# A change to a kernel

A Trainium2 kernel in Tile. Each change is traced through the code before it is run; then its result is given, and at the end why.

## The inputs

From the reference program:

~~~python
D_MODEL = 1024
BATCH = 1
SEQ = 1024
DEPTH = 2
N_MIXERS = 2
N_HEADS = 16
HEAD_DIM = D_MODEL // N_HEADS
CONV_WIDTH = 3
BRANCHES = ((128, 1), (512, 4), (2048, 16))
NUM_BUCKETS = 32
MAX_DISTANCE = 2048
D_FF = ((8 * D_MODEL // 3 + 255) // 256) * 256
EPS = 1e-6
NEG_INF = -1e30
kernel_name = "hybrid_shortconv_dilated_attn_swiglu"
_drawn_inputs = setup_inputs
def setup_inputs(seed: int = 0) -> dict:
    key = jax.random.key(seed)
    ks = jax.random.split(key, 14)
    n_conv = (DEPTH + 1) // 2
    n_attn = DEPTH // 2
    f32 = jnp.float32
    nrm = lambda k, shape, scale: jax.random.normal(k, shape, f32) * scale
    return {
        "x": nrm(ks[0], (BATCH, SEQ, D_MODEL), 1.0),
        "mix_norm": 1.0 + nrm(ks[1], (DEPTH, D_MODEL), 0.05),
        "ffn_norm": 1.0 + nrm(ks[2], (DEPTH, D_MODEL), 0.05),
        "final_norm": 1.0 + nrm(ks[3], (D_MODEL,), 0.05),
        "conv_w_in": nrm(ks[4], (n_conv, D_MODEL, 3 * D_MODEL), D_MODEL ** -0.5),
        "conv_kernel": nrm(ks[5], (n_conv, CONV_WIDTH, D_MODEL), CONV_WIDTH ** -0.5),
        "conv_w_out": nrm(ks[6], (n_conv, D_MODEL, D_MODEL), D_MODEL ** -0.5),
        "attn_w_qkv": nrm(ks[7], (n_attn, D_MODEL, 3 * D_MODEL), D_MODEL ** -0.5),
        "attn_w_out": nrm(ks[8], (n_attn, D_MODEL, D_MODEL), D_MODEL ** -0.5),
        "rel_bias": nrm(ks[9], (NUM_BUCKETS, N_HEADS), 0.2),
        "ffn_w_gate": nrm(ks[10], (DEPTH, D_MODEL, D_FF), D_MODEL ** -0.5),
        "ffn_w_up": nrm(ks[11], (DEPTH, D_MODEL, D_FF), D_MODEL ** -0.5),
        "ffn_w_down": nrm(ks[12], (DEPTH, D_FF, D_MODEL), D_FF ** -0.5),
    }
def setup_inputs(seed=0):
    import zlib
    import numpy as np
    out = dict(_drawn_inputs(seed))
    spreads = {}
    factors = {'rel_bias': 3.245}
    for name, (base, spread) in spreads.items():
        noise = np.random.default_rng([zlib.crc32(name.encode()), seed]).standard_normal(out[name].shape)
        drawn = base * np.exp(spread * noise) if base else spread * noise
        out[name] = __import__('jax').numpy.asarray(drawn.astype(out[name].dtype))
    for name, factor in factors.items():
        out[name] = (out[name] * factor).astype(out[name].dtype)
    return out
~~~

## The kernel

This version passes the check below. Parts that the changes do not touch are left out, as marked.

~~~python
import math
from contextlib import ExitStack
import numpy as np
import concourse.bass as bass
import concourse.tile as tile
from concourse import bass_isa, mybir
from concourse._compat import with_exitstack
F32 = mybir.dt.float32
F32R = mybir.dt.float32r
AF = mybir.ActivationFunctionType
ALU = mybir.AluOpType
PSUM = bass.MemoryType.PSUM
DRAM = bass.MemoryType.DRAM
S = 1024
D = 1024
DF = 2816
H = 16
KT = D // 128
FT = DF // 128
HALF = 512
NPAIR = H // 2
EPS = 1e-6
NEG = -1e30
# ... lines 24 to 29 stand in the diff
L1 = 15 * A1 + 16
L2 = 3 * A2 + 64
G0 = N1
G3 = G0 + N2
NG = G3 + 64
def t5_bucket(dist):
    exact = NBUCKET // 2
    df = np.maximum(dist, 1).astype(np.float32)
    large = exact + (np.log(df / np.float32(exact)) / np.float32(math.log(MAXDIST / exact))
                     * np.float32(NBUCKET - exact)).astype(np.int32)
    return np.where(dist < exact, dist, np.minimum(large, NBUCKET - 1))
def bucket_rows():
    oh = np.zeros((NBUCKET + 1, NG), np.float32)
    def put(col, steps, dilation, ok):
        oh[t5_bucket(np.array(steps * dilation))[()] if ok else NBUCKET, col] = 1.0
    for f in range(N1):
        e, a = f // A1 - 15, f % A1 - 7
        d = 16 * a + e
        put(N1 - 1 - f, d, 1, 0 <= d <= 128)
    for f in range(N2):
        e, a = f // A2 - 3, f % A2 - 31
        d = 4 * a + e
        put(G0 + N2 - 1 - f, d, 4, 0 <= d <= 128)
    for a in range(64):
        put(G3 + 63 - a, a, 16, True)
    return oh
def view(t, off, dims):
    return bass.AP(tensor=t.tensor, offset=t.offset + off, ap=[t.ap[0]] + [list(d) for d in dims])
@with_exitstack
def trunk(ctx: ExitStack, tc: tile.TileContext, x, gains_in, cwi, ck, cwo, wqkv, wo, relb,
          wg, wu, wd, oneh, ident, out):
    nc = tc.nc
    consts = ctx.enter_context(tc.tile_pool(name="consts", bufs=1))
    pages = ctx.enter_context(tc.tile_pool(name="pages", bufs=1))
    psum = ctx.enter_context(tc.tile_pool(name="psum", bufs=8, space=PSUM))
# ... lines 65 to 141 stand in the diff
        for i, k in enumerate(ks):
# ... lines 143 to 159 stand in the diff
    class Norm:
# ... lines 161 to 254 stand in the diff
        nc.vector.memset(rel, NEG)
        nc.gpsimd.dma_start(rel[:NBUCKET], relb)
        t = [page("t0"), page("t1")]
        for c0, c1 in ((0, 512), (512, G0), (G0, G0 + 512), (G0 + 512, NG)):
            w, g = c1 - c0, int(c0 >= G0)
            oh = half_page("oh")
            nc.gpsimd.dma_start(oh[:NBUCKET + 1, :w], oneh[:, c0:c0 + w])
            b = bank()
            nc.tensor.matmul(b[:H, :w], rel, oh[:NBUCKET + 1, :w], start=True, stop=True)
            nc.vector.tensor_copy(t[g][:H, c0 - g * G0:c1 - g * G0], b[:H, :w])
        c0 = N2 - 1 - (3 * A2 + 31 + 63)
        b2, b3 = t[1][:H, c0:c0 + 64], t[1][:H, N2:N2 + 64]
        d, m = half_page("d"), half_page("m")
        d, m = d[:H, :64], m[:H, :64]
        nc.vector.tensor_tensor(out=m, in0=b2, in1=b3, op=ALU.max)
        nc.vector.tensor_tensor(out=d, in0=b2, in1=b3, op=ALU.min)
        nc.vector.tensor_tensor(out=d, in0=d, in1=m, op=ALU.subtract)
        nc.scalar.activation(d, d, AF.Exp)
        nc.scalar.activation(d, d, AF.Ln, bias=1.0)
        nc.vector.tensor_tensor(out=b2, in0=m, in1=d, op=ALU.add)
        nc.gpsimd.dma_start(tables[:, 0:G0], t[0][:H, :G0])
        nc.gpsimd.dma_start(tables[:, G0:G3], t[1][:H, :N2])
    def load_bias(h):
        t = scope["pool"].tile([128, L1 + L2], F32, name="bias", tag="bias", bufs=2)
        base = tables.offset + h * G3
        for r4 in range(4):
            nc.sync.dma_start(t[32 * r4:32 * r4 + 32, 0:L1],
                              bass.AP(tensor=tables.tensor, offset=base + A1 * r4, ap=[[4 * A1, 4], [1, 8], [1, L1]]))
# ... lines 283 to 293 stand in the diff
        in_class = lambda t, off=0: view(t, off, [[32, 4], [128, 4], [1, 32]])
        def class_dst(t, h):
            return view(t, h * HALF, [[128, 4], [32, 4], [1, 32]])
        def to_blocks(dst, src):
            for h in range(2):
                nc.gpsimd.tensor_copy(view(dst, h * HALF, [[128, 4], [8, 16], [1, 8]]),
# ... lines 300 to 312 stand in the diff
                        nc.vector.tensor_tensor(out=class_dst(VT[p], h), in0=in_class(b),
                                                in1=in_class(norm.rstd, h * HALF), op=ALU.mult)
                        if h == 1:
                            VB[p] = page("vb")
                            to_blocks(VB[p], VT[p])
                    elif part == 1:
                        if h == 0:
                            KS[p] = page("ka", F32R), page("kb", F32R)
                        ka, kb = KS[p]
                        t = half_page("kf")
                        nc.vector.tensor_tensor(out=class_dst(t, 0), in0=in_class(b),
                                                in1=in_class(norm.rstd, h * HALF), op=ALU.mult)
                        nc.scalar.activation(ka[0:64, s], t[0:64], AF.Copy)
                        nc.scalar.activation(kb[64:128, s], t[64:128], AF.Copy)
                        nc.vector.tensor_tensor(out=ka[64:128, s], in0=t[0:64], in1=ka[0:64, s], op=ALU.subtract)
                        nc.vector.tensor_tensor(out=kb[0:64, s], in0=t[64:128], in1=kb[64:128, s], op=ALU.subtract)
                        if h == 1:
                            KB[p] = page("kba", F32R), page("kbb", F32R)
                            to_blocks(KB[p][0], ka)
                            to_blocks(KB[p][1], kb)
                    else:
                        if h == 0:
                            QS[p] = page("qa", F32R), page("qb", F32R)
                            QLO[p] = page("ql", F32R)
                        qa, qb = QS[p]
                        t = half_page("qf")
                        nc.vector.scalar_tensor_tensor(t, b, 0.125, norm.rstd[:, s], op0=ALU.mult, op1=ALU.mult)
                        for d in (0, 64):
                            nc.scalar.activation(qa[d:d + 64, s], t[0:64], AF.Copy)
                            nc.scalar.activation(qb[d:d + 64, s], t[64:128], AF.Copy)
                        nc.vector.tensor_tensor(out=QLO[p][0:64, s], in0=t[0:64], in1=qa[0:64, s], op=ALU.subtract)
                        nc.vector.tensor_tensor(out=QLO[p][64:128, s], in0=t[64:128], in1=qb[64:128, s], op=ALU.subtract)
                    yield
        def transposes(p):
            v, vb = VT.pop(p), VB.pop(p)
            for g in range(4):
                b = bank()
                for i in range(4):
                    u = 4 * g + i
                    src = (vb if u < 8 else v)[:, u % 8 * 128:u % 8 * 128 + 128]
                    nc.tensor.transpose(b[:, i * 128:(i + 1) * 128], src, eye)
                for a in range(2):
                    nc.scalar.activation(vx[:, 4 * g:4 * g + 4, 128 * a:128 * a + 64],
                                         view(b, 64 * a, [[128, 4], [1, 64]]), AF.Copy)
                yield
        def scores(p, a, st):
            ks, qs = KS[p][a], QS[p][a]
            part = slice(64 * a, 64 * a + 64)
            kb, q2 = KB[p][a], QLO[p][part]
            bias = st["bias"]
            lf, lh, ld, lp = page("lf"), half_page("lh"), page("ld"), page("lp")
            st.update(lf=lf, lh=lh, ld=ld, lp=lp)
            def mm(o, k, u, qoff, qdims):
                k = k[:, u * 128:u * 128 + 128]
                nc.tensor.matmul(o, k, view(qs, qoff, qdims), start=True, stop=False)
                nc.tensor.matmul(o, k[part], view(q2, qoff, qdims), start=False, stop=True)
            kd = [[128, 4], [1, 32]]
            for c in range(2):
                b = bank()
                for i in range(2):
                    r4 = 2 * c + i
                    mm(b[:, 256 * i:256 * i + 256], ks, r4, r4 * 32, [[512, 2], [128, 4], [1, 32]])
                for ih in range(2):
                    nc.vector.tensor_tensor(out=view(lf, ih * HALF + 64 * c, [[128, 4], [32, 2], [1, 32]]),
                                            in0=view(b, 128 * ih, [[32, 4], [256, 2], [1, 32]]),
                                            in1=view(bias, L1 + L2 - 1 - 32 * ih, [[-A2, 4], [0, 2], [-1, 32]]),
                                            op=ALU.add)
                yield
            b = bank()
            for r4 in range(4):
                mm(b[:, 128 * r4:128 * r4 + 128], ks, 4 + r4, HALF + r4 * 32, kd)
            nc.vector.tensor_tensor(out=view(lh, 0, [[128, 4], [32, 4], [1, 32]]),
                                    in0=view(b, 0, [[32, 4], [128, 4], [1, 32]]),
                                    in1=view(bias, L1 + L2 - 1, [[-A2, 4], [0, 4], [-1, 32]]), op=ALU.add)
            m = page("m")
            st["m"] = m
            nc.vector.tensor_tensor(out=m[:, HALF:], in0=lf[:, HALF:], in1=lh, op=ALU.max)
            yield
            for j in range(0, 8, 2):
                b = bank()
                for i in range(2):
                    jj = j + i
                    if jj < 7:
                        mm(b[:, 256 * i:256 * i + 256], kb, jj,
                           blk(jj), [[blk(jj + 1) - blk(jj), 2], [32, 16], [1, 8]])
                    else:
                        mm(b[:, 256:384], kb, jj, blk(jj), [[32, 16], [1, 8]])
                nc.vector.tensor_tensor(out=view(ld, blk(j), [[32, 16], [8, 2], [1, 8]]),
                                        in0=view(b, 0, [[8, 16], [256, 2], [1, 8]]),
                                        in1=view(bias, L1 - 1, [[-A1, 16], [0, 2], [-1, 8]]), op=ALU.add)
                n = 2 if j < 6 else 1
                step = blk(j + 2) - blk(j + 1) if n == 2 else 8
                nc.vector.tensor_tensor(out=view(lp, blk(j + 1), [[32, 16], [step, n], [1, 8]]),
                                        in0=view(b, 128, [[8, 16], [256, n], [1, 8]]),
                                        in1=view(bias, L1 - 1 - 8, [[-A1, 16], [0, n], [-1, 8]]), op=ALU.add)
                if j == 2:
                    nc.vector.tensor_tensor(out=m[:, :HALF], in0=lf[:, :HALF], in1=ld[:, :HALF], op=ALU.max)
                    q = lambda t: view(t, 8, [[32, 16], [1, 24]])
                    nc.vector.tensor_tensor(out=q(m), in0=q(m), in1=q(lp), op=ALU.max)
                yield
            nc.vector.tensor_tensor(out=m[:, HALF:], in0=m[:, HALF:], in1=ld[:, HALF:], op=ALU.max)
            nc.vector.tensor_tensor(out=m[:, HALF:], in0=m[:, HALF:], in1=lp[:, HALF:], op=ALU.max)
            mb = page("mb")
            st["mb"] = mb
            nc.gpsimd.partition_all_reduce(mb, m, 128, bass_isa.ReduceOp.max)
            yield
        def softmax(st):
            lf, lh, ld, lp, mb = (st[n] for n in ("lf", "lh", "ld", "lp", "mb"))
            for dst, m in ((lf, mb), (lh, mb[:, HALF:]), (ld, mb),
                           (view(lp, 8, [[32, 16], [1, 24]]), view(mb, 8, [[32, 16], [1, 24]])),
                           (lp[:, HALF:], mb[:, HALF:])):
                nc.vector.tensor_tensor(out=dst, in0=dst, in1=m, op=ALU.subtract)
                nc.scalar.activation(dst, dst, AF.Exp)
                yield
        def values(p, a, st):
            lf, lh, ld, lp = (st[n] for n in ("lf", "lh", "ld", "lp"))
            acc = [bank(), bank()]
            kd = [[128, 4], [1, 32]]
            b1 = [[32, 16], [1, 8]]
            def mm(ih, off, dims, u, rhs, first=False, last=False):
                nc.tensor.matmul(view(acc[ih], off, dims), vx[:, u, 64 * a:64 * a + 128], rhs,
                                 start=first, stop=last)
            for ih in range(2):
                for r4 in range(4):
                    mm(ih, r4 * 32, kd, 8 + r4, view(lf, ih * HALF + r4 * 32, kd), first=r4 == 0)
                    if r4 % 2:
                        yield
            for r4 in range(4):
                mm(1, r4 * 32, kd, 12 + r4, view(lh, r4 * 32, kd))
                if r4 % 2:
                    yield
            for j in range(8):
                off = (j % 4) * 8
                mm(j // 4, off, b1, j, view(ld, blk(j), b1), last=False)
                if j:
                    mm(j // 4, off, b1, j - 1, view(lp, blk(j), b1), last=j % 4 == 3)
                yield
            o, z = st["o"], st["z"]
            n0 = slice(64 * a, 64 * a + 64)
            z0 = slice(64 - 64 * a, 128 - 64 * a)
            for ih in range(2):
                s = slice(ih * HALF, (ih + 1) * HALF)
                nc.scalar.activation(z[n0, s], acc[ih][z0], AF.Copy)
# ... lines 456 to 462 stand in the diff
            yield from softmax(st[0])
            yield "gap"
            yield from softmax(st[1])
            yield from values(p, 0, st[0])
            yield from values(p, 1, st[1])
            nc.vector.reciprocal(z, z)
            nc.vector.tensor_tensor(out=o, in0=o, in1=z, op=ALU.mult)
            nc.gpsimd.dma_start(odram[p], o)
        def merge(a, b, na, nb):
            ia = ib = 0
            da = db = False
            while not (da and db):
                if not da and (db or ia * nb <= ib * na):
                    da = next(a, StopIteration) is StopIteration
                    ia += 1
# ... lines 478 to 500 stand in the diff
            X[n] = None
        run(qkv(0, first=True))
        run(transposes(0))
        for p in range(NPAIR):
            if p < NPAIR - 1:
# ... lines 506 to 550 stand in the diff
        return w.reshape(k // 128, 128, n // 128, 128).transpose(2, 1, 0, 3).reshape(n // 128, 128, k)
    def cols(v):
        return v.reshape(-1, KT, 128).transpose(2, 0, 1)
    x = i["x"][0].T.reshape(D, 2, 32, 16).transpose(0, 1, 3, 2).reshape(KT, 128, S)
    gains = np.concatenate([i["mix_norm"], i["ffn_norm"], i["final_norm"][None]], 0)
    return dict(
        x=x, gains=cols(gains),
        conv_w_in=tiles(i["conv_w_in"][0]),
        conv_kernel=i["conv_kernel"][0].reshape(3, KT, 128).transpose(2, 1, 0),
        conv_w_out=tiles(i["conv_w_out"][0]),
        attn_w_qkv=tiles(i["attn_w_qkv"][0]), attn_w_out=tiles(i["attn_w_out"][0]),
        rel_bias=i["rel_bias"],
        ffn_w_gate=np.stack([tiles(w) for w in i["ffn_w_gate"]]),
        ffn_w_up=np.stack([tiles(w) for w in i["ffn_w_up"]]),
        ffn_w_down=np.stack([tiles(w) for w in i["ffn_w_down"]]),
        one_hot=bucket_rows(), identity=np.eye(128, dtype=np.float32),
    )
def kernel(**inputs):
    import concourse.bacc as bacc
    from concourse.bass_utils import run_bass_kernel_spmd
    nc = bacc.Bacc("TRN2", target_bir_lowering=False, num_devices=1)
    arrays, aps = {}, {}
    for name, a in layouts({k: np.asarray(v) for k, v in inputs.items()}).items():
        arrays[f"in_{name}"] = np.ascontiguousarray(a)
        aps[name] = nc.dram_tensor(f"in_{name}", a.shape, mybir.dt.from_np(a.dtype), kind="ExternalInput").ap()
    out = nc.dram_tensor("out_0", (KT, 128, S), F32, kind="ExternalOutput").ap()
    with tile.TileContext(nc) as tc:
        trunk(tc, aps["x"], aps["gains"], aps["conv_w_in"], aps["conv_kernel"],
# ... lines 579 to 582 left out
    return np.ascontiguousarray(got.reshape(D, 2, 16, 32).transpose(1, 3, 2, 0).reshape(1, S, D))
~~~

## The check

Each version is built for the chip and then run in the instruction-level simulator with its race detector on. The run must end, and the outputs must be finite and agree with the reference within bounds. A version can fail by a data race, a semaphore race, a deadlock, NaN or inf, wrong values, a read of memory that it has not written, or a refusal by the build. The simulator fills memory that was never written with NaN and refuses most reads of bytes that still belong to an earlier tile. Tile gives a tile its slot at its first write; tiles of one tag take their slots in the order in which the code first writes them, while other ready work may be reordered; a deadlock over slots is found when the kernel is built.

## Change 1, to the kernel above

~~~diff
--- before.py
+++ after.py
@@ -24,6 +24,7 @@
 NBUCKET = 32
 MAXDIST = 2048
 CHUNKS = (6, 6, 5, 5)
+PAGES = 43
 A1, E1 = 23, 31
 A2, E2 = 95, 7
 N1, N2 = A1 * E1, A2 * E2
@@ -65,77 +66,112 @@
     dram = ctx.enter_context(tc.tile_pool(name="dram", bufs=1, space=DRAM))
     ctx.enter_context(tc.manual_schedule())
     def page(name, dt=F32):
-        return pages.tile([128, 1024], dt, name=name, tag="page", bufs=45)
+        return pages.tile([128, 1024], dt, name=name, tag="page", bufs=PAGES)
     scope = {}
     def half_page(name, dt=F32):
         return scope["pool"].tile([128, 512], dt, name=name, tag="half", bufs=scope["halves"])
     def bank():
         return psum.tile([128, 512], F32, name="bank", tag="bank")
+    def half(h):
+        return slice(h * HALF, (h + 1) * HALF)
     gains = consts.tile([128, 5, KT], F32)
     taps = consts.tile([128, KT, 3], F32)
     ones = consts.tile([128, 128], F32)
     eye = consts.tile([128, 128], F32)
     eps = consts.tile([128, 1], F32)
     zcol = consts.tile([128, 2, 1], F32)
-    slabs = []
-    def slab(key, src):
-        slabs.append((key, src))
+    def split(src, dst=None):
+        w = src.shape[1]
+        if dst is None:
+            if w <= HALF:
+                t = page("w", F32R)
+                dst = t[:, :w], t[:, HALF:HALF + w]
+            else:
+                dst = page("w_hi", F32R)[:, :w], page("w_lo", F32R)[:, :w]
+        hi, lo = dst
+        nc.scalar.activation(hi, src, AF.Copy)
+        nc.vector.tensor_tensor(out=lo, in0=src, in1=hi, op=ALU.subtract)
+        return hi, lo
+    raw_src, raw_tile, raw_state = [], {}, [0]
+    ops, made, op_state = [], {}, [0, 0]
+    def load_raw(upto):
+        while raw_state[0] < min(upto + 1, len(raw_src)):
+            i = raw_state[0]
+            raw_tile[i] = page("raw")
+            nc.sync.dma_start(raw_tile[i][:, :raw_src[i].shape[1]], raw_src[i])
+            raw_state[0] += 1
+    def get_raw(i, ahead=2):
+        load_raw(i + ahead)
+        return raw_tile[i]
+    def ensure(upto):
+        while op_state[0] < min(upto + 1, len(ops)):
+            made[op_state[0]] = ops[op_state[0]][1]()
+            op_state[0] += 1
+    def take(key, ahead=1):
+        i = op_state[1]
+        assert ops[i][0] == key, (ops[i][0], key)
+        ensure(i + ahead)
+        op_state[1] += 1
+        return made.pop(i)
+    def add_slab(key, src):
+        i = len(raw_src)
+        raw_src.append(src)
+        ops.append((key, lambda: split(get_raw(i)[:, :src.shape[1]])))
+    def add_pair(u, src0, src1):
+        i = len(raw_src)
+        raw_src.extend((src0, src1))
+        t = {}
+        def combo(a, b, op):
+            c = half_page("combo")
+            nc.vector.tensor_tensor(out=c, in0=a, in1=b, op=op)
+            return c
+        a11 = lambda: get_raw(i)[:, :HALF]
+        a12 = lambda: get_raw(i)[:, HALF:]
+        a21 = lambda: get_raw(i + 1)[:, :HALF]
+        a22 = lambda: get_raw(i + 1)[:, HALF:]
+        def s2():
+            t["s1"] = combo(a21(), a22(), ALU.add)
+            t["s2"] = combo(t["s1"], a11(), ALU.subtract)
+            return split(t["s2"])
+        make = {
+            1: lambda: split(a11()), 2: lambda: split(a12()), 6: s2, 5: lambda: split(t.pop("s1")),
+            7: lambda: split(combo(a11(), a21(), ALU.subtract)), 4: lambda: split(a22()),
+            3: lambda: split(combo(a12(), t.pop("s2"), ALU.subtract)),
+        }
+        return {m: (("m", u, m), f) for m, f in make.items()}
     for j in range(KT):
         for part in (1, 2, 0):
-            slab(("ci", j, part), cwi[part * KT + j])
+            add_slab(("ci", j, part), cwi[part * KT + j])
         if j % 4 == 3:
             for n in range(KT):
-                slab(("co", j // 4, n), cwo[n][:, (j - 3) * 128:(j + 1) * 128])
+                add_slab(("co", j // 4, n), cwo[n][:, (j - 3) * 128:(j + 1) * 128])
+    def ffn_order():
+        order = [(0, 1), (0, 2), (1, 1), (1, 2)]
+        for u in range(FT):
+            order += [(u, 6), (u, 5), (u, 7)]
+            if 1 <= u < FT - 1:
+                order += [(u + 1, 1), (u + 1, 2)]
+            order += [(u, 4), (u, 3)]
+        return order
     def ffn_slabs(i):
+        units = []
+        for u in range(FT):
+            w = (wg, wu)[u % 2][i]
+            units.append(add_pair((i, u), w[u - u % 2], w[u - u % 2 + 1]))
+        ops.extend(units[u][m] for u, m in ffn_order())
         f0 = 0
         for c, nf in enumerate(CHUNKS):
-            for f in range(f0, f0 + nf):
-                slab(("g", i, f), wg[i, f])
-                slab(("u", i, f), wu[i, f])
             for n in range(KT):
-                slab(("d", i, c, n), wd[i, n][:, f0 * 128:(f0 + nf) * 128])
+                add_slab(("d", i, c, n), wd[i, n][:, f0 * 128:(f0 + nf) * 128])
             f0 += nf
     ffn_slabs(0)
     for p in range(NPAIR):
         for part in (2, 1, 0):
-            slab(("qkv", p, part), wqkv[part * KT + p])
+            add_slab(("qkv", p, part), wqkv[part * KT + p])
     for g in range(2):
         for n in range(KT):
-            slab(("ao", g, n), wo[n][:, g * 512:(g + 1) * 512])
+            add_slab(("ao", g, n), wo[n][:, g * 512:(g + 1) * 512])
     ffn_slabs(1)
-    raws, ready = {}, {}
-    state = {"raw": 0, "prep": 0, "use": 0}
-    AHEAD_RAW, AHEAD = 3, 1
-    def load_raw():
-        i = state["raw"]
-        if i >= len(slabs):
-            return
-        key, src = slabs[i]
-        raws[i] = page("raw")
-        nc.sync.dma_start(raws[i][:, :src.shape[1]], src)
-        state["raw"] += 1
-    def split(raw, w, name):
-        hi, lo = page(name + "_hi", F32R), page(name + "_lo", F32R)
-        nc.scalar.activation(hi[:, :w], raw[:, :w], AF.Copy)
-        nc.vector.tensor_tensor(out=lo[:, :w], in0=raw[:, :w], in1=hi[:, :w], op=ALU.subtract)
-        return hi, lo
-    def prep():
-        i = state["prep"]
-        if i >= len(slabs):
-            return
-        while state["raw"] <= min(i, len(slabs) - 1):
-            load_raw()
-        ready[i] = split(raws.pop(i), slabs[i][1].shape[1], "w")
-        state["prep"] += 1
-    def weights(key):
-        i = state["use"]
-        assert slabs[i][0] == key, (slabs[i][0], key)
-        while state["prep"] <= min(i + AHEAD, len(slabs) - 1):
-            prep()
-        while state["raw"] < min(i + AHEAD_RAW + 1, len(slabs)):
-            load_raw()
-        state["use"] += 1
-        return ready.pop(i)
     def product(w, ks, acts, banks):
         whi, wlo = w
         n = len(ks)
@@ -143,17 +179,24 @@
             ahi, alo = acts[k]
             a = slice(i * 128, (i + 1) * 128)
             first, last = i == 0, i == n - 1
-            for h in banks:
-                s = slice(h * HALF, (h + 1) * HALF)
-                nc.tensor.matmul(banks[h], whi[:, a], ahi[:, s], start=first, stop=False)
-                nc.tensor.matmul(banks[h], whi[:, a], alo[:, s], start=False, stop=False)
-                nc.tensor.matmul(banks[h], wlo[:, a], ahi[:, s], start=False, stop=last)
+            for (c0, c1), b in banks.items():
+                s = slice(c0, c1)
+                b = b[:, :c1 - c0]
+                nc.tensor.matmul(b, whi[:, a], ahi[:, s], start=first, stop=False)
+                nc.tensor.matmul(b, whi[:, a], alo[:, s], start=False, stop=False)
+                nc.tensor.matmul(b, wlo[:, a], ahi[:, s], start=False, stop=last)
             yield
-    def run(gen):
-        for _ in gen:
+    def run(*gens):
+        for _ in zip(*gens):
             pass
+        for g in gens:
+            for _ in g:
+                pass
+    HALVES = ((0, HALF), (HALF, S))
+    def two_banks():
+        return {c: bank() for c in HALVES}
     def both(w, ks, acts):
-        banks = {0: bank(), 1: bank()}
+        banks = two_banks()
         run(product(w, ks, acts, banks))
         return banks
     X = [None] * KT
@@ -161,94 +204,249 @@
         def __init__(self, gi):
             self.g = gi
             self.h = {}
+            self.acc = self.rstd = None
+        def gain(self, k):
+            return gains[:, self.g, k:k + 1]
+        def square(self, k, c0=0, c1=S):
+            s = slice(c0, c1)
+            if self.acc is None:
+                self.acc = page("acc")
+                self.rstd = page("rstd")
+            if k == 0:
+                nc.scalar.activation(self.acc[:, s], X[k][:, s], AF.Square)
+            else:
+                sq = page("sq")
+                nc.scalar.activation(sq[:, s], X[k][:, s], AF.Square)
+                nc.vector.tensor_tensor(out=self.acc[:, s], in0=self.acc[:, s], in1=sq[:, s], op=ALU.add)
         def add(self, k):
-            g = gains[:, self.g, k:k + 1]
             hi, lo = page("h_hi", F32R), page("h_lo", F32R)
-            nc.scalar.activation(hi, X[k], AF.Identity, scale=g)
-            nc.vector.scalar_tensor_tensor(lo, X[k], g, hi, op0=ALU.mult, op1=ALU.subtract)
+            nc.scalar.activation(hi, X[k], AF.Identity, scale=self.gain(k))
+            nc.vector.scalar_tensor_tensor(lo, X[k], self.gain(k), hi, op0=ALU.mult, op1=ALU.subtract)
             self.h[k] = (hi, lo)
             self.square(k)
-        def square(self, k):
-            if k == 0:
-                self.acc = page("acc")
-                nc.scalar.activation(self.acc, X[k], AF.Square)
-            else:
-                sq = page("sq")
-                nc.scalar.activation(sq, X[k], AF.Square)
-                nc.vector.tensor_tensor(out=self.acc, in0=self.acc, in1=sq, op=ALU.add)
-        def stats(self):
-            self.rstd = rstd = page("rstd")
-            for h in range(2):
-                s = slice(h * HALF, (h + 1) * HALF)
-                b = bank()
-                nc.tensor.matmul(b, ones, self.acc[:, s], start=True, stop=True)
-                nc.scalar.activation(rstd[:, s], b, AF.Sqrt, scale=1.0 / D, bias=eps)
-                nc.vector.reciprocal(rstd[:, s], rstd[:, s])
+        def stats(self, c0, c1):
+            w = c1 - c0
+            nt = w // 128
+            b = bank()
+            for t in range(nt):
+                nc.tensor.matmul(b[:, t:t + 1], self.acc[:, c0 + 128 * t:c0 + 128 * t + 128], ones[:, 0:1],
+                                 start=True, stop=True)
+            r = consts.tile([128, 4], F32, name="r", tag="r", bufs=2)
+            nc.scalar.activation(r[:, :nt], b[:, :nt], AF.Sqrt, scale=1.0 / D, bias=eps)
+            nc.vector.reciprocal(r[:, :nt], r[:, :nt])
+            diag = half_page("diag")
+            nc.vector.tensor_tensor(out=view(diag, 0, [[128, nt], [1, 128]]), in0=view(eye, 0, [[0, nt], [1, 128]]),
+                                    in1=view(r, 0, [[1, nt], [0, 128]]), op=ALU.mult)
+            b = bank()
+            nc.tensor.matmul(b[:, :w], ones, diag[:, :w], start=True, stop=True)
+            nc.scalar.activation(self.rstd[:, c0:c1], b[:, :w], AF.Copy)
+        def all_stats(self):
+            for c in HALVES:
+                self.stats(*c)
     def add_to_x(n, banks):
-        for h in banks:
-            s = slice(h * HALF, (h + 1) * HALF)
-            nc.vector.tensor_tensor(out=X[n][:, s], in0=X[n][:, s], in1=banks[h], op=ALU.add)
-    def split_half(hi, lo, s, src):
-        nc.scalar.activation(hi[:, s], src, AF.Copy)
-        nc.vector.tensor_tensor(out=lo[:, s], in0=src, in1=hi[:, s], op=ALU.subtract)
-    def conv(norm, after):
+        for (c0, c1), b in banks.items():
+            nc.vector.tensor_tensor(out=X[n][:, c0:c1], in0=X[n][:, c0:c1], in1=b[:, :c1 - c0], op=ALU.add)
+    def conv(norm, group1):
         z = {}
         for j in range(KT):
             groups = [page("groups") for h in range(2)]
-            pc = both(weights(("ci", j, 1)), range(KT), norm.h)
             if j == 0:
-                norm.stats()
-            pu = both(weights(("ci", j, 2)), range(KT), norm.h)
-            for h in range(2):
-                s = slice(h * HALF, (h + 1) * HALF)
+                pc, pu = two_banks(), two_banks()
+                run(product(take(("ci", j, 1)), range(KT), norm.h, pc),
+                    product(take(("ci", j, 2)), range(KT), norm.h, pu))
+                norm.all_stats()
+            else:
+                pc = both(take(("ci", j, 1)), range(KT), norm.h)
+                pu = both(take(("ci", j, 2)), range(KT), norm.h)
+            for h, k in enumerate(HALVES):
+                s = half(h)
                 c, u = half_page("c"), half_page("u")
-                nc.vector.tensor_tensor(out=c, in0=pc[h], in1=norm.rstd[:, s], op=ALU.mult)
-                nc.vector.tensor_tensor(out=u, in0=pu[h], in1=norm.rstd[:, s], op=ALU.mult)
+                nc.vector.tensor_tensor(out=c, in0=pc[k], in1=norm.rstd[:, s], op=ALU.mult)
+                nc.vector.tensor_tensor(out=u, in0=pu[k], in1=norm.rstd[:, s], op=ALU.mult)
                 nc.vector.tensor_tensor(out=groups[h][:, 64:576], in0=c, in1=u, op=ALU.mult)
                 pad = lambda t, off, n: view(t, off, [[32, 2], [1, n]])
                 nc.gpsimd.tensor_copy(pad(groups[h], 1, 31), pad(groups[h], 512, 31))
                 nc.gpsimd.tensor_copy(pad(groups[h], 0, 1), pad(groups[0], 543, 1) if h else zcol)
-            pb = both(weights(("ci", j, 0)), range(KT), norm.h)
-            zhi, zlo = page("z_hi", F32R), page("z_lo", F32R)
-            z[j] = (zhi, zlo)
-            for h in range(2):
-                s = slice(h * HALF, (h + 1) * HALF)
+            pb = both(take(("ci", j, 0)), range(KT), norm.h)
+            z[j] = page("z_hi", F32R), page("z_lo", F32R)
+            for h, k in enumerate(HALVES):
+                s = half(h)
                 y, b = half_page("y"), half_page("b")
                 tap = lambda w: groups[h][:, 32 * w:32 * w + 512]
                 nc.vector.tensor_scalar(y, tap(0), taps[:, j, 0:1], None, op0=ALU.mult)
                 nc.vector.scalar_tensor_tensor(y, tap(1), taps[:, j, 1:2], y, op0=ALU.mult, op1=ALU.add)
                 nc.vector.scalar_tensor_tensor(y, tap(2), taps[:, j, 2:3], y, op0=ALU.mult, op1=ALU.add)
-                nc.vector.tensor_tensor(out=b, in0=pb[h], in1=norm.rstd[:, s], op=ALU.mult)
+                nc.vector.tensor_tensor(out=b, in0=pb[k], in1=norm.rstd[:, s], op=ALU.mult)
                 nc.vector.tensor_tensor(out=y, in0=y, in1=b, op=ALU.mult)
-                split_half(zhi, zlo, s, y)
-            if j % 4 == 3:
+                split(y, [t[:, s] for t in z[j]])
+            if j == 3:
                 for n in range(KT):
-                    add_to_x(n, both(weights(("co", j // 4, n)), range(j - 3, j + 1), z))
-                    if j == KT - 1:
+                    add_to_x(n, both(take(("co", 0, n)), range(4), z))
+        group1("co", range(4, 8), z)
+    class Swiglu:
+        def __init__(self, i, norm):
+            self.i, self.norm = i, norm
+            self.b = {m: [None] * 4 for m in range(1, 8)}
+            self.f = {}
+        def col(self, m, j, h, k, free=False):
+            x, s = X[4 * j + k], half(h)
+            t = half_page("hcol")
+            nc.vector.scalar_tensor_tensor(t, x[:, s], self.norm.gain(4 * j + k), self.norm.rstd[:, s],
+                                           op0=ALU.mult, op1=ALU.mult)
+            self.f[j, h, k] = t
+            if m:
+                self.b[m][k] = self.split(t)
+        def split(self, t):
+            p = page("b", F32R)
+            return split(t, (p[:, :HALF], p[:, HALF:]))
+        def first_half(self):
+            for k in range(4):
+                self.col(1, 0, 0, k)
+                yield
+            for k in range(4):
+                self.col(2, 1, 0, k)
+                yield
+        def second_half(self):
+            f = self.f
+            sub = lambda eng, out, a, b: eng.tensor_tensor(out=out, in0=a, in1=b, op=ALU.subtract)
+            for k in range(4):
+                self.col(0, 0, 1, k)
+                self.col(0, 1, 1, k)
+                b11, b12, b21, b22 = f[0, 0, k], f[0, 1, k], f[1, 0, k], f[1, 1, k]
+                t2 = half_page("t2")
+                sub(nc.vector, b11, b12, b11)
+                sub(nc.vector, t2, b22, b11)
+                self.b[6][k] = self.split(t2)
+                sub(nc.gpsimd, b12, b22, b12)
+                sub(nc.gpsimd, b21, b21, t2)
+            for m, key in ((5, (0, 0)), (7, (0, 1)), (4, (1, 0)), (3, (1, 1))):
+                for k in range(4):
+                    self.b[m][k] = self.split(f.pop(key + (k,)))
+        def mm(self, u, m, b, start=False):
+            hi, lo = take(("m", (self.i, u), m), 3)
+            for k in range(4):
+                bhi, blo = self.b[m][k]
+                a = slice(k * 128, k * 128 + 128)
+                nc.tensor.matmul(b, hi[:, a], bhi, start=start and k == 0, stop=False, skip_group_check=True)
+                nc.tensor.matmul(b, hi[:, a], blo, start=False, stop=False, skip_group_check=True)
+                nc.tensor.matmul(b, lo[:, a], bhi, start=False, stop=k == 3, skip_group_check=True)
+        def hidden(self, filled):
+            st, gate = {}, {}
+            def out(u, c, v):
+                if u % 2 == 0:
+                    g = half_page("gate") if v.tensor.name in banks else v
+                    nc.scalar.activation(g, v, AF.Silu)
+                    gate[c] = g
+                    return
+                g = gate.pop(c)
+                nc.vector.tensor_tensor(out=g, in0=v, in1=g, op=ALU.mult)
+                nc.gpsimd.dma_start(hid_dram[self.i][u - 1 + c[0]][:, half(c[1])], g)
+            def save(b):
+                t = half_page("part")
+                nc.scalar.activation(t, b, AF.Copy)
+                return t
+            def add(t, b):
+                nc.vector.tensor_tensor(out=t, in0=t, in1=b, op=ALU.add)
+                return t
+            banks = set()
+            def new_bank():
+                b = bank()
+                banks.add(b.tensor.name)
+                return b
+            for n, (u, m) in enumerate(ffn_order()):
+                d = st.setdefault(u, {})
+                if m == 1:
+                    d["p"] = new_bank()
+                    self.mm(u, 1, d["p"], True)
+                    d["u1"] = save(d["p"])
+                elif m == 2:
+                    q = new_bank()
+                    self.mm(u, 2, q, True)
+                    out(u, (0, 0), add(d.pop("u1"), q))
+                elif m == 6:
+                    self.mm(u, 6, d["p"])
+                    d["u2"] = save(d["p"])
+                elif m == 5:
+                    d["r"] = new_bank()
+                    self.mm(u, 5, d["r"], True)
+                elif m == 7:
+                    self.mm(u, 7, d["p"])
+                    out(u, (1, 1), add(save(d["p"]), d["r"]))
+                elif m == 4:
+                    self.mm(u, 4, d["p"])
+                    out(u, (1, 0), d.pop("p"))
+                else:
+                    self.mm(u, 3, d["r"])
+                    out(u, (0, 1), add(d.pop("u2"), d.pop("r")))
+                filled(n)
+        def load(self, f, hid):
+            t = page("hin")
+            nc.sync.dma_start(t, hid_dram[self.i][f])
+            hid[f] = split(t)
+        def run(self, early, after, final=None):
+            def filled(n):
+                if n == 0:
+                    early()
+                if n == 3:
+                    self.second_half()
+                    X[:] = [None] * KT
+            self.hidden(filled)
+            hid = {}
+            for f in range(CHUNKS[0]):
+                self.load(f, hid)
+            for n in range(KT):
+                if X[n] is None:
+                    X[n] = page("x")
+                    nc.sync.dma_start(X[n], spill[n])
+            f0 = 0
+            for c, nf in enumerate(CHUNKS):
+                last = c == len(CHUNKS) - 1
+                nxt = {}
+                ks = range(f0, f0 + nf)
+                if last and final:
+                    final(("d", self.i, c), ks, hid)
+                    break
+                for n in range(KT):
+                    add_to_x(n, both(take(("d", self.i, c, n)), ks, hid))
+                    if last:
                         after(n)
-    def ffn(i, norm, after):
-        f0 = 0
-        for c, nf in enumerate(CHUNKS):
-            hid = {}
-            for f in range(f0, f0 + nf):
-                pg = both(weights(("g", i, f)), range(KT), norm.h)
-                if f == 0:
-                    norm.stats()
-                pu = both(weights(("u", i, f)), range(KT), norm.h)
-                hid[f] = page("f_hi", F32R), page("f_lo", F32R)
-                for h in range(2):
-                    s = slice(h * HALF, (h + 1) * HALF)
-                    a, u = half_page("a"), half_page("u")
-                    nc.vector.tensor_tensor(out=a, in0=pg[h], in1=norm.rstd[:, s], op=ALU.mult)
-                    nc.scalar.activation(a, a, AF.Silu)
-                    nc.vector.tensor_tensor(out=u, in0=pu[h], in1=norm.rstd[:, s], op=ALU.mult)
-                    nc.vector.tensor_tensor(out=u, in0=a, in1=u, op=ALU.mult)
-                    split_half(*hid[f], s, u)
+                    elif n < CHUNKS[c + 1]:
+                        self.load(f0 + nf + n, nxt)
+                hid = nxt
+                f0 += nf
+    def by_columns(key, ks, acts, pieces, each, between):
+        w = {}
+        for i, piece in enumerate(pieces):
             for n in range(KT):
-                add_to_x(n, both(weights(("d", i, c, n)), range(f0, f0 + nf), hid))
-                if c == len(CHUNKS) - 1:
-                    after(n)
-            f0 += nf
+                if i == 0:
+                    w[n] = take(key + (n,))
+                banks = {piece: bank()}
+                run(product(w[n], ks, acts, banks))
+                add_to_x(n, banks)
+                each(n, piece)
+                between(i, n)
+    spill = [dram.tile([128, 1024], F32, name=f"spill{n}") for n in range(KT)]
+    hid_dram = [[dram.tile([128, 1024], F32, name=f"hid{i}_{f}") for f in range(FT)] for i in range(2)]
+    def into_ffn(i, norm):
+        sw = Swiglu(i, norm)
+        def group1(key, ks, acts):
+            pre = []
+            def between(j, n):
+                if j == 1 and n == 1:
+                    norm.stats(0, HALF)
+                    pre.append(sw.first_half())
+                if pre:
+                    next(pre[0], None)
+                    next(pre[0], None) if n > 4 else None
+                if j == 1:
+                    nc.gpsimd.dma_start(spill[n], X[n])
+                    if n == 5:
+                        ensure(op_state[1] + 2)
+            by_columns((key, 1), ks, acts, HALVES, lambda n, c: norm.square(n, *c), between)
+            run(pre[0])
+        def early():
+            norm.stats(HALF, S)
+        return sw, group1, early
     tables = dram.tile([H, G3], F32, name="tables")
     def bias_tables():
         rel = consts.tile([NBUCKET + 1, H], F32, name="rel")
@@ -283,11 +481,10 @@
         nc.sync.dma_start(t[:, L1:L1 + L2], bass.AP(tensor=tables.tensor, offset=base + G0,
                                                     ap=[[A2, 4], [1, 32], [1, L2]]))
         return t
-    spill = [dram.tile([128, 1024], F32, name=f"spill{n}") for n in range(KT)]
     odram = [dram.tile([128, 1024], F32, name=f"odram{n}") for n in range(NPAIR)]
     def blk(j):
         return (j // 4) * HALF + (j % 4) * 8
-    def attention(norm, after):
+    def attention(norm, group1):
         KS, KB, QS, QLO, VT, VB = {}, {}, {}, {}, {}, {}
         vx = scope["pool"].tile([128, 16, 192], F32, name="vx", tag="vx", bufs=1)
         nc.vector.memset(vx[:, :, 64:128], 1.0)
@@ -300,13 +497,13 @@
                                       view(src, h * HALF, [[8, 4], [32, 16], [1, 8]]))
         def qkv(p, first=False):
             for part in (2, 1, 0):
-                w = weights(("qkv", p, part))
+                w = take(("qkv", p, part))
                 for h in range(2):
-                    s = slice(h * HALF, (h + 1) * HALF)
+                    s = half(h)
                     b = bank()
-                    yield from product(w, range(KT), norm.h, {h: b})
+                    yield from product(w, range(KT), norm.h, {HALVES[h]: b})
                     if first and part == 2 and h == 0:
-                        norm.stats()
+                        norm.all_stats()
                     if part == 2:
                         if h == 0:
                             VT[p] = page("vt")
@@ -456,7 +653,7 @@
                 nc.scalar.activation(o[n0, s], acc[ih][n0], AF.Copy)
             yield
         def heads(p):
-            o, z = page("o"), page("z")
+            o, z = (scope["pool"].tile([128, 1024], F32, name=n, tag=n, bufs=1) for n in "oz")
             st = [dict(bias=load_bias(2 * p + a), o=o, z=z) for a in range(2)]
             yield from scores(p, 0, st[0])
             yield from scores(p, 1, st[1])
@@ -478,23 +675,23 @@
                 else:
                     db = next(b, StopIteration) is StopIteration
                     ib += 1
-        def out_product(g, ps, wait):
+        def attended(ps):
             acts = {}
             for p in ps:
                 t = page("oin")
                 nc.sync.dma_start(t, odram[p])
-                acts[p] = split(t, 1024, "o")
+                acts[p] = split(t)
+            return acts
+        def out_product(g, ps):
+            acts = attended(ps)
             for n in range(KT):
-                w = weights(("ao", g, n))
-                if X[n] is None:
-                    X[n] = page("x")
-                    nc.sync.dma_start(X[n], spill[n])
-                for h in range(2):
+                w = take(("ao", g, n))
+                X[n] = page("x")
+                nc.sync.dma_start(X[n], spill[n])
+                for c in HALVES:
                     b = bank()
-                    yield from product(w, ps, acts, {h: b})
-                    add_to_x(n, {h: b})
-                if g == 1:
-                    after(n)
+                    yield from product(w, ps, acts, {c: b})
+                    add_to_x(n, {c: b})
         bias_tables()
         for n in range(KT):
             nc.gpsimd.dma_start(spill[n], X[n])
@@ -506,45 +703,55 @@
                 merge(qkv(p + 1), heads(p), 54, 50)
                 run(transposes(p + 1))
             else:
-                merge(out_product(0, range(0, 4), True), heads(p), 64, 50)
-        run(out_product(1, range(4, 8), False))
+                merge(out_product(0, range(0, 4)), heads(p), 64, 50)
+        group1("ao", range(4, 8), attended(range(4, 8)))
+    nc.scalar.dma_start(gains, gains_in)
+    load_raw(0)
     for n in range(KT):
         X[n] = page("x")
-    nc.sync.dma_start(X[0], x[0])
-    load_raw()
-    nc.gpsimd.dma_start(gains, gains_in)
-    for n in range(1, KT):
         nc.sync.dma_start(X[n], x[n])
-    load_raw()
+        if n == 1:
+            load_raw(1)
+    load_raw(2)
     nc.gpsimd.dma_start(taps, ck)
     nc.gpsimd.dma_start(eye, ident)
     nc.vector.memset(ones, 1.0)
     nc.vector.memset(eps, EPS)
     nc.vector.memset(zcol, 0.0)
-    norm = Norm(0)
-    for n in range(KT):
-        norm.add(n)
-    nxt = Norm(2)
     with tc.tile_pool(name="first", bufs=1) as scope["pool"]:
-        scope["halves"] = 8
-        conv(norm, nxt.add)
-        norm, nxt = nxt, Norm(1)
-        ffn(0, norm, nxt.add)
-    norm, nxt = nxt, Norm(3)
+        scope["halves"] = 17
+        norm = Norm(0)
+        ensure(0)
+        for n in range(KT):
+            norm.add(n)
+            if n == 1:
+                ensure(1)
+        sw, group1, early = into_ffn(0, Norm(2))
+        conv(norm, group1)
+        norm = Norm(1)
+        sw.run(early, norm.add)
     with tc.tile_pool(name="second", bufs=1) as scope["pool"]:
         scope["halves"] = 4
-        attention(norm, nxt.add)
-    norm, nxt = nxt, Norm(4)
+        sw, group1, early = into_ffn(1, Norm(3))
+        attention(norm, group1)
     with tc.tile_pool(name="third", bufs=1) as scope["pool"]:
-        scope["halves"] = 8
-        ffn(1, norm, nxt.square)
-    nxt.stats()
-    for n in range(KT):
-        for h in range(2):
-            s = slice(h * HALF, (h + 1) * HALF)
-            nc.vector.scalar_tensor_tensor(X[n][:, s], X[n][:, s], gains[:, 4, n:n + 1], nxt.rstd[:, s],
-                                           op0=ALU.mult, op1=ALU.mult)
-        nc.sync.dma_start(out[n], X[n])
+        scope["halves"] = 17
+        norm = Norm(4)
+        def final(key, ks, hid):
+            pieces = ((0, HALF), (HALF, 768), (768, S))
+            def finish(i):
+                norm.stats(*pieces[i])
+                s = slice(*pieces[i])
+                for n in range(KT):
+                    nc.vector.scalar_tensor_tensor(X[n][:, s], X[n][:, s], norm.gain(n), norm.rstd[:, s],
+                                                   op0=ALU.mult, op1=ALU.mult)
+                    nc.sync.dma_start(out[n][:, s], X[n][:, s])
+            def between(i, n):
+                if i and n == 1:
+                    finish(i - 1)
+            by_columns(key, ks, hid, pieces, lambda n, c: norm.square(n, *c), between)
+            finish(len(pieces) - 1)
+        sw.run(early, None, final)
 def layouts(i):
     def tiles(w):
         k, n = w.shape
~~~

### Trace

1. Hunks in order.
 - `PAGES = 43`: tag "page" drops from 45 to 43 slots.
 - Weight stream: `slab/prep/weights` become `raw_src`, `ops`, `ensure`, `take`, and a `split` that packs hi and lo into one page when the width is at most 512. `add_pair` makes seven Winograd operands per unit using "half" tiles named combo.
 - `product`, `run`, `both`: banks are keyed by column range.
 - `Norm`: `square` takes columns; `stats` uses narrow matmuls, a new consts tag "r" (2 slots) and a half tile diag.
 - `conv` ends in `group1`. `ffn` becomes `Swiglu`, with half tiles hcol, t2, part and gate, pages b, and DRAM `hid_dram`.
 - `by_columns`, `into_ffn`; `spill` moves earlier.
 - Attention: `o` and `z` become own tags; the last output product goes through `group1`.
 - Driver: halves 17, 4, 17; a column-wise final norm.

2. Space, in bytes per partition. First scope: 43·4096 = 176128, plus 17·2048 = 34816, gives 210944. Consts padded to 32: gains 160, taps 96, ones 512, eye 512, eps 32, zcol 32, rel 64, r 2·32 = 64, in all 1472. Total 212416. The Trainium skill's SBUF page gives 224 KiB less a 16 KiB descriptor scratch, about 208 KiB. It fits by about 400. Second scope: 176128 + 8192 + vx 12288 + bias 2·2848 + o,z 8192 + 1472 = 211968, which also fits.

3. Is the new `stats` right? `matmul(b[:, t:t+1], self.acc[...128 columns], ones[:, 0:1])` puts the sum of squares of token 128t+q on partition q. `diag` is eye[p,q]·r[p,t], and `ones` as stationary operand sums over p, so every partition receives r[q,t]. The four start matmuls in one bank use disjoint columns and none accumulates later; the PSUM page says that a start clears bits, not data. This closes.

4. Is the Winograd algebra right? Operands: s1 = a21+a22, s2 = s1−a11, then a11−a21, and a12−s2. In `second_half`: T1 = b12−b11, t2 = b22−T1, T3 = b22−b12, and b21−t2, which is the usual T4 negated. Bank p runs P1, +P6 (saved as u2), +P7, then +P4 with the negated operand, giving C21. Bank r holds P5, then +P3. C12 = u2 + r, C22 = saved p + r, C11 = P1+P2. Output labels (0,0), (1,1), (1,0), (0,1) agree. The reads of p between groups are at bank level and tracked by Tile. Values are right if the program gets that far.

5. Pages in conv. At j=3 before the last `take`: X 8, h 16, rstd 1, groups 2, z 6 = 33; weight in use 2, raws 3, next weight 1: 39 of 43. In `hidden`: b 28, weights 4, raws 5: 37. No overflow there.

6. Does the "half" tag hold with 17 slots in the first scope? By hand:
 - `first_half` makes 4 hcol through `col(1, 0, 0, k)` and 4 through `col(2, 1, 0, k)`. All sit in `self.f` and are read again in `second_half`, so 8 stay live.
 - `hidden` order starts (0,1), (0,2), (1,1), (1,2), (0,6), (0,5), (0,7), (0,4), (0,3). `mm` calls `take(..., 3)`. At n=1 `ensure` reaches (0,6), whose `s2()` makes combos s1 and s2. At n=2 it reaches (0,5), the last read of s1. At n=3 it reaches (0,7). (0,3), the last reader of s2 by `t.pop("s2")`, is made only at n=5.
 - u=0's part/gate tile for (0,0) is finished at n=3 by `out(1, (0,0), ...)`.
 - `filled(3)` runs `second_half`. Each k adds two hcol. At k=3 there are 16 hcol, s2, and the new `t2`: 18 tiles for 17 slots.

7. Can anything free a slot before that t2 is written? s2 goes free only after the combo of (0,3), itself a later half tile. An hcol goes free only after its split in the final `for m, key in ((5, (0, 0)), ...)` loop. Those splits write fresh "page" tiles b, which come after `self.b[6][3] = self.split(t2)` in the page order, and that split reads t2. Tiles of one tag are first written in code order, so reordering other work cannot help. t2 waits for a slot whose release waits for t2: a cycle.

8. The second scope is a stronger instance. `scope["halves"] = 4`, and `attention(norm, group1)` calls `group1("ao", ...)` inside that pool. There `sw.first_half()`, stepped by the `next(pre[0], None)` calls, makes eight hcol from `scope["pool"]` with `bufs=scope["halves"]`, four slots. f[0,0,0] to f[0,0,3] fill them, apart from any diag slot that frees itself. The fifth, `col(2, 1, 0, 0)`, needs a slot, yet the first four are last read by the m=5 split in `second_half`, reached from `sw.run` in the third scope. `group1` cannot complete its eight columns. The same tiles are also read after their pool's `with` block ends. How the builder treats that late read is not shown; the slot cycle does not depend on it.

9. Remaining places.
 - `run` with `zip` of two eight-step products, then draining each generator, loses no matmul.
 - X pages are dropped after `second_half`, and `spill[n]` is written after both column pieces were added, so the reload has data.
 - `sub(nc.gpsimd, ...)` takes SBUF operands only, legal for that engine.
 - In the final pieces, `norm.stats` of piece i−1 runs at n==1 of the next piece, after all eight squares of piece i−1.
 - `nc.scalar.dma_start(gains, ...)` precedes its readers in the traced code.

10. Weighing. Arithmetic, bank use and space close, space with only about 400 bytes to spare. The half-slot count fails on every schedule: first in the first scope, 18 against 17 at k=3 of `second_half`, and again in the second scope, eight long-lived hcol against 4. Both are slot cycles found when the kernel is built. The remaining doubt is whether the use of tiles beyond their pool is refused earlier in another form. The forecast is a deadlock.

Verdict before the run: it deadlocks (chance of passing: 4 in 100).

### Result

The version deadlocked.

~~~text
DeadlockException: Deadlock detected!
Tile t2_2660 (needed by I-2662, InstTensorTensor from kernel.py::311) is waiting for a slot of tag 'half' of pool 'first' (bufs=17); all of that tag's slots are held by combo_2562, hcol_2369, hcol_2392, hcol_2415, hcol_2438, hcol_2461, hcol_2466, hcol_2499, hcol_2504, hcol_2620, hcol_2622, hcol_2632, hcol_2634, hcol_2644, hcol_2646, hcol_2656, hcol_2658.
If the tiles on a line above must be live at the same time, raise bufs= for their tag or give some of them another tag.
  line 784, in kernel: with tile.TileContext(nc) as tc:
~~~

## Trying a fix

Steps 6 and 7 found this fault: `t2_2660` meets all 17 `first` slots held by `combo_2562` and sixteen `hcol` tiles. Step 8's four slots in `second` are the same slip. The repair removes `t2` and runs the last `group1` in `third`, since SBUF has under 1,000 bytes spare.

~~~diff
--- before.py
+++ after.py
@@ -313,12 +313,12 @@
                 self.col(0, 0, 1, k)
                 self.col(0, 1, 1, k)
-                b11, b12, b21, b22 = f[0, 0, k], f[0, 1, k], f[1, 0, k], f[1, 1, k]
-                t2 = half_page("t2")
+                b11, b12, b21, b22 = f.pop((0, 0, k)), f[0, 1, k], f[1, 0, k], f[1, 1, k]
                 sub(nc.vector, b11, b12, b11)
-                sub(nc.vector, t2, b22, b11)
-                self.b[6][k] = self.split(t2)
+                self.b[5][k] = self.split(b11)
+                sub(nc.vector, b11, b22, b11)
+                self.b[6][k] = self.split(b11)
                 sub(nc.gpsimd, b12, b22, b12)
-                sub(nc.gpsimd, b21, b21, t2)
-            for m, key in ((5, (0, 0)), (7, (0, 1)), (4, (1, 0)), (3, (1, 1))):
+                sub(nc.gpsimd, b21, b21, b11)
+            for m, key in ((7, (0, 1)), (4, (1, 0)), (3, (1, 1))):
                 for k in range(4):
                     self.b[m][k] = self.split(f.pop(key + (k,)))
@@ -705,5 +705,5 @@
             else:
                 merge(out_product(0, range(0, 4)), heads(p), 64, 50)
-        group1("ao", range(4, 8), attended(range(4, 8)))
+        return lambda: group1("ao", range(4, 8), attended(range(4, 8)))
     nc.scalar.dma_start(gains, gains_in)
     load_raw(0)
@@ -734,7 +734,8 @@
         scope["halves"] = 4
         sw, group1, early = into_ffn(1, Norm(3))
-        attention(norm, group1)
+        last_group = attention(norm, group1)
     with tc.tile_pool(name="third", bufs=1) as scope["pool"]:
         scope["halves"] = 17
+        last_group()
         norm = Norm(4)
         def final(key, ks, hid):
~~~

Splitting b11 for product 5 before overwriting it with t2 frees one hcol per k: at k=3 there are 13 hcol and one combo, 14 of 17. The eight late hcol now live wholly in `third`. Pool sizes stay the same; the b pages made earlier give about 35 of 43. The risk is a hidden fault in attention, where about 41 pages are counted, or in code the build never reached; the chance is fairly good. Chance of passing: 77 in 100.

The patched version passed the check.

The run confirms that both half-tile cycles are gone and that the pages fit in 43 slots, though not that either hunk would pass alone, and nothing was run on a chip. The patch cures the fault and keeps the change. It gives up some overlap: the second subtraction into `b11` waits for the split of product 5, and half tiles of the last `group1` wait for memory of pool `second`.

## Why change 1 failed

The rule, from the stated check: tiles of one tag get their slots in code order, so a holder whose last reader must itself wait for the waiting tile, through data or through the order of its own or another tag, can never make room for it. Before the change no half tile of the FFN was kept for a later loop: `ffn` took `a` and `u` afresh for each half and read them for the last time in that same pass of the loop.

On a chip. The build stops while the instructions are being ordered, so no program exists and nothing reaches a chip.

The trace in hindsight. Steps 6 and 7 decided it, and both hold. The totals of step 2 recount to 212416 and 211968.

Step 8 named a second cycle in the second scope. It was never reported, since the build stopped in pool "first", and the patched version removes it together with the first. The failing run therefore settles only the first cycle. Whether the use of tiles beyond their pool would have been refused stays open, because the patched version no longer does it: the eight hcol are now made and read in the third scope.

Step 5's view that 43 pages are enough is borne out by the patched version, which keeps `PAGES = 43` and builds to the end.

To carry over. When a change keeps tiles of one tag in a dictionary for a later loop, count all live tiles of that tag at the last trip, prefetched operands included. If they fill the slots, ask whether any holder's last reader can run without the next tile, directly or through the slot order of another tag.
